# A change to a kernel

A Trainium2 kernel in raw Bass. Each change is traced through the code before it is run; then its result is given, and at the end why.

## The inputs

From the reference program:

~~~python
D_MODEL = 1024
BATCH = 1
SEQ = 256
DEPTH = 2
HEAD_DIM = 64
POOL_WIDTH = D_MODEL // 4
POOL_WINDOWS = (2, 4, 8, 16)
N_POOL_GROUPS = len(POOL_WINDOWS)
POOL_GC = POOL_WIDTH // N_POOL_GROUPS
ATTN_WIDTH = D_MODEL - POOL_WIDTH
N_ATTN_HEADS = ATTN_WIDTH // HEAD_DIM
DIL_PATTERNS = ((128, 1), (512, 4), (2048, 16))
HEADS_PER_PATTERN = N_ATTN_HEADS // len(DIL_PATTERNS)
ROT_DIM = HEAD_DIM // 4
ROPE_THETA = 500000.0
BLK = 128
D_FF = 4 * D_MODEL
PLE_DIM = 256
EPS = 1e-6
DEPTH_2 = 1
GRID_W = 64
CTX_LEN = 256
DN_HEADS = 4
DN_DK = 128
DN_DV = 128
DN_KEY = DN_HEADS * DN_DK
DN_VAL = DN_HEADS * DN_DV
DN_CONV = 3
CHUNK = 64
SC_WIDTH = 512
SC_CONV = 3
FN_GROUPS = 4
FN_GROUP_DIM = 128
FN_WIDTH = FN_GROUPS * FN_GROUP_DIM
N_BRANCH = 3
D_FF_2 = ((8 * D_MODEL // 3 + 255) // 256) * 256
IN_SIZES = (2 * DN_KEY + DN_VAL, DN_VAL, 4 * DN_HEADS, 3 * SC_WIDTH, FN_WIDTH)
N_IN = 2 * DN_KEY + DN_VAL + DN_VAL + 4 * DN_HEADS + 3 * SC_WIDTH + FN_WIDTH
def setup_inputs(seed=0):
    out = dict(first_inputs(seed))
    for name, value in second_inputs(seed + 1).items():
        if name != "x":
            out[name + "_2"] = value
    return out
def setup_inputs(seed=0):
    import zlib
    import numpy as np
    out = dict(_drawn_inputs(seed))
    spreads = {}
    factors = {'norm1': 4.89,
     'pool_scale': 5.317,
     'norm3': 200.0,
     'ctx_2': 34.408,
     'c_ctx_2': 52.512,
     'norm1_g_2': 6.743,
     'dn_onorm_g_2': 178.795,
     'b_gate_2': 8.0,
     'norm2_g_2': 64.0,
     'final_g_2': 28.112,
     'norm2': 7.203,
     'dn_a_log_2': 3.393,
     'dn_dt_bias_2': 3.375,
     'w_fn_out_2': 3.956}
    for name, (base, spread) in spreads.items():
        noise = np.random.default_rng([zlib.crc32(name.encode()), seed]).standard_normal(out[name].shape)
        drawn = base * np.exp(spread * noise) if base else spread * noise
        out[name] = jnp.asarray(drawn.astype(out[name].dtype))
    for name, factor in factors.items():
        out[name] = (out[name] * factor).astype(out[name].dtype)
    return out
~~~

## The kernel

This version passes the check below. Parts that the changes do not touch are left out, as marked.

~~~python
from contextlib import ExitStack
import numpy as np
import concourse.bass as bass
from concourse import mybir
F32 = mybir.dt.float32
F32R = mybir.dt.float32r
I32 = mybir.dt.int32
ALU = mybir.AluOpType
ACT = mybir.ActivationFunctionType
AX = mybir.AxisListType
P = 128
T = 256
# ... lines 13 to 15 left out
DEPTH = 2
HEAD = 64
# ... lines 18 to 20 left out
ROT = HEAD // 4
THETA = 500000.0
FF = 4096
FF2 = 2816
DN_H = 4
GRID_W = 64
# ... lines 27 to 32 stand in the diff
PI_A = 6.28125
PI_B = 0.0019350051879882812
PI_C = float(TWO_PI - PI_A - PI_B)
RAW = 4
PIECES = 4
CH = 2048
# ... lines 39 to 43 left out
SSQ2_AT = 3
LATE_MODS = 8
ROPE_MOVES = 16 * 4
def const_columns():
    at, out = 0, {}
    for name, width in (
# ... lines 50 to 56 stand in the diff
        at += width
    return out, at
def const_tables():
    cols, total = const_columns()
    a = np.zeros((P, total), np.float64)
    def put(name, v):
        s, w = cols[name]
        a[:, s:s + w] = v
    p = np.arange(P)[:, None]
    f = np.arange(P)[None, :]
    put("ident", p == f)
    put("ones", 1.0)
    half = ROT // 2
    inv = np.zeros((P, 1))
    for m in range(P):
        d = m % HEAD
        if d < ROT:
            inv[m, 0] = (-1.0 if d < half else 1.0) * np.float32(THETA) ** np.float32(-2.0 * (d % half) / ROT)
    put("inv_freq", inv)
# ... lines 76 to 78 left out
    mask = np.zeros((P, 3, 384))
    for g, (window, dil) in enumerate(GROUPS):
        for qt in range(TT):
            k = np.arange(P * (qt + 1))[None, :]
            dist = p + P * qt - k
            ok = (dist >= 0) & (dist % dil == 0) & (dist // dil <= window // dil)
            mask[:, g, P * qt:P * qt + k.size] = np.where(ok, 0.0, -BIG)
    put("mask", mask.reshape(P, -1))
    t = np.arange(T)
    cnt = np.zeros((P, 2, T))
    for i in range(2):
        for h in range(2):
            cnt[HEAD * h:HEAD * (h + 1), i] = 1.0 / np.minimum(t + 1, POOL_WINDOWS[2 * i + h])
    put("inv_cnt", cnt.reshape(P, -1))
    put("cum0", p <= f)
    put("cum1", p >= f)
    put("up0", np.where(f >= p, BIG, -BIG))
    put("up1", np.where(f <= p, BIG, -BIG))
# ... lines 97 to 106 stand in the diff
    ang = TWO_PI * ((p * f) % P) / P
    put("dft_ch", np.concatenate([np.cos(ang), np.sin(ang)], 1) / np.sqrt(P))
    return a.astype(np.float32)
LAYER_VECS = (("norm1", KT), ("norm2", KT), ("norm3", KT), ("pool_scale", 2))
LV = sum(n for _, n in LAYER_VECS)
TILE_A = (("final_norm", KT), ("norm1_g_2", KT), ("norm2_g_2", KT), ("final_g_2", KT),
# ... lines 113 to 115 left out
    out, at = {}, DEPTH * LV
# ... lines 117 to 138 left out
CTX_TOLD = dict(ba=1, ba2=1, sq=2, kn=2, rs=2, g=1, gcol=1, ecol_tok=2, bcol=1, tg=4,
                dl=0, el=4, A=4, P=2, T=2, XI=2, X=2 * LEVELS, Z=2 * (LEVELS - 1), N=2 * (LEVELS - 1), T2=2 * (LEVELS - 2),
                vb=4, kd=4, uw=4, vnew=2, state=4)
class Banks:
    def __init__(self, full, free):
        self.full, self.free = full, free
# ... lines 145 to 200 left out
    for at, entry in ((0, ("mod", 2 * j)), (1, ("mod", 2 * j + 1)), (1, ("modr", j)), (2, ("modc", j))):
# ... lines 202 to 212 left out
class Stream:
    def __init__(self):
        self.chunks, self.at, self.split, self.direct = [], {}, {}, {}
    def add(self, name, src, n=CH, direct=False):
        self.at[name] = len(self.chunks)
# ... lines 218 to 220 left out
    def slot(self, name):
# ... lines 222 to 226 left out
    def pieces(self, name, half=0):
# ... lines 228 to 232 left out
def two_blocks(nc, a, out):
    K, NK = const_columns()
    V, ROWS_A, NV = vec_columns()
    with ExitStack() as ctx:
# ... lines 237 to 239 left out
        def S(name):
            if name not in sems:
                sems[name] = ctx.enter_context(nc.semaphore(name))
            return sems[name]
# ... lines 244 to 270 left out
        ps = [ctx.enter_context(nc.psum_tensor(f"bank{b}", [P, 512], F32)) for b in range(8)]
# ... lines 272 to 287 left out
        def col(name, i=0, n=1):
            s = K[name][0] + i
            return kt[:, s:s + n]
        def vcol(name, i=0):
            return vec[:, V[name] + i:V[name] + i + 1]
        ident, ones = col("ident", 0, P), col("ones", 0, P)
        eps_col, lnq_col = col("eps"), col("ln_q")
        A = Arena()
# ... lines 296 to 302 left out
        g_A = A(4, 512)
        g_X = A(4, 512)
        g_T = A(4, 512)
# ... lines 306 to 392 left out
        def split_hi(act, name, halves=(0, 1)):
            n = st.width(name)
            for half in halves:
                slot = st.piece(name, half)
                if name == (0, 0) and half == 0:
                    act.wait_ge(S("first_half"), 16)
                elif name == (0, 0) or half == 0:
                    act.wait_ge(landed[st.slot(name)], st.loads(name))
# ... lines 401 to 403 left out
                nc.scalar.activation(whi[:, slot, 0:n], raw[:, st.slot(name), n * half:n * (half + 1)],
                                     ACT.Copy).then_inc(hi_ready, 1)
        def split_lo(dve, name, halves=(0, 1)):
            n = st.width(name)
            for half in halves:
                slot = st.piece(name, half)
                dve.wait_ge(hi_ready, st.pieces(name, half))
                nc.vector.tensor_tensor(wlo[:, slot, 0:n], raw[:, st.slot(name), n * half:n * (half + 1)],
                                        whi[:, slot, 0:n].bitcast(F32), ALU.subtract).then_inc(lo_ready, 1)
# ... lines 413 to 420 left out
        def project(pe, name, out_tile, kts, act_hi, act_lo, wait_act=None, first=True, last=True):
# ... lines 422 to 424 left out
            for half in range(2):
                slot = st.piece(name, half)
# ... lines 427 to 440 left out
        def project_wide(pe, name, two_banks, wait_act=None):
            for half in range(2):
                slot = st.piece(name, half)
# ... lines 444 to 459 left out
        def project_rows(pe, name, first_bank, hi, lo, first, last, half_way):
            for half in range(2):
                slot = st.piece(name, half)
# ... lines 463 to 481 left out
        def project_whole(pe, name, bank, act):
            pe.wait_ge(landed[st.slot(name)], st.loads(name))
# ... lines 484 to 489 left out
        def project_tokens(pe, name, bank):
            for half in range(2):
                slot = st.piece(name, half)
# ... lines 493 to 505 left out
        def all_heads(v):
            return v.unsqueeze(1).broadcast_to([P, DN_H, v.shape[1]])
        def h4(v):
            return v.rearrange("p (h n) -> p h n", h=DN_H)
        def pair(b):
            return ps[b][:, :].rearrange("p (m t) -> p m t", m=2)
        def chunk_of(g):
            return g // 2, g % 2
        class Delta:
            def __init__(self, small, sil, ktok, vtok, g_a, g_x, g_t, scr, g_kb, rs):
# ... lines 516 to 520 left out
                self.z_sm = small[:, 256:1280].rearrange("p (g n) -> p g n", g=2)
# ... lines 522 to 524 left out
                self.vb = flat[:, 2048:3072].rearrange("p (g n) -> p g n", g=2)
                self.kb = g_kb
                self.ktok, self.vtok, self.A, self.X, self.T, self.scr, self.rs = ktok, vtok, g_a, g_x, g_t, scr, rs
            def beta_of(self, g):
                d, n = chunk_of(g)
                return self.ba_beta[:, n, 4 * d:4 * d + 4]
# ... lines 531 to 548 stand in the diff
        def in_blocks(x, l):
            return x.rearrange("p (n s b) -> p n s b", s=2, b=1 << l)
# ... lines 551 to 557 stand in the diff
        ctx_tiles = [("k", 0), ("k", 1), ("v", 0), ("v", 1)]
        lat_tiles = [("q", 0), ("q", 1)] + ctx_tiles
        def conv_middle(x, b, tile):
            for m in range(2):
                ins = nc.scalar.activation(x[:, tile + m, :], ps[b][:, T * m:T * (m + 1)], ACT.Identity,
                                           scale=vcol("dn_conv_w_2", 12 + tile + m))
            return ins
        def conv_sides(dve, x, b, tile, row):
# ... lines 566 to 571 left out
            for m in range(2):
                y, z = view(x[:, tile + m, :]), view(ps[b][:, T * m:T * (m + 1)])
                ins = nc.vector.scalar_tensor_tensor(y[:, :, 0:row - 1], z[:, :, 1:row],
# ... lines 575 to 578 left out
        def ba_rows_sum(b, terms):
            for i, (k, x) in enumerate(terms):
                at, w = 32 * (i % 4), w_ba_row[:, 16 * k:16 * k + 32]
                mm = nc.tensor.matmul(ps[b][at:at + 32, 0:T], w, x, start=i < 4, stop=i >= len(terms) - 4,
                                      skip_group_check=True)
# ... lines 584 to 590 left out
        def act_ba_rows(act, part, rows):
            b = banks.wait_full(act, f"{part}_ba_rows")
            nc.scalar.activation(rows[:, 0:T], ps[b][:, 0:T], ACT.Copy).then_inc(banks.free[b], 1)
# ... lines 594 to 605 left out
        def pe_delta(pe, part, d_, take, fill):
            lat = part == "lat"
            told = lambda name, n: (S("dn_" + name), n + (CTX_TOLD[name] if lat else 0))
            C = lambda use: banks.claim(pe, f"{part}_{use}", take())
            F = banks.filled
            q_n, k_n, v_n, scr, z_sm = d_.q, d_.k, d_.v, d_.scr, d_.z_sm
            g_A, g_X, g_T = d_.A, d_.X, d_.T
            fill("ba")
            for i in range(4 if lat else 2):
                pe.wait_ge(*told("sq", i + 1))
                b = C(f"l2{i}")
                F(nc.tensor.matmul(ps[b][:, :], ones, scr[i % 2], start=True, stop=True), b)
            pe.wait_ge(*told("g", 1))
# ... lines 619 to 626 left out
            for n in range(TT):
                pe.wait_ge(*told("kn", 2))
# ... lines 629 to 639 left out
            def row_sums(g):
                d, n = chunk_of(g)
                pe.wait_ge(*told("tg", g + 1))
# ... lines 643 to 651 left out
            for i, g in enumerate(BY_CHUNK):
# ... lines 653 to 655 left out
                if d == 0:
                    b = C(f"kk{g}")
                    for hh in range(DN_H):
# ... lines 659 to 661 left out
                if lat and d == 0:
# ... lines 663 to 665 left out
                    for hh in range(DN_H):
                        mm = nc.tensor.matmul(ps[b][:, P * hh:P * (hh + 1)], k_n[:, hh, P * n:P * (n + 1)],
                                              q_n[:, hh, P * n:P * (n + 1)], start=True, stop=True)
                    F(mm, b)
                if not lat and i < 3:
                    row_sums(BY_CHUNK[i + 1])
                fill(f"T{i}")
            fill("P")
            for n in range(TT):
# ... lines 675 to 690 stand in the diff
                    pe.wait_ge(*told("Z", 2 * (lv - 1) + n + 1))
                    if lv > 1:
                        pe.wait_ge(*told("T2", 2 * (lv - 2) + n + 1))
                    else:
# ... lines 695 to 724 stand in the diff
            for step in range(2):
                for d in range(2):
                    g = group_of(d, step)
                    if lat or step == 1:
                        if step == 1:
                            pe.wait_ge(*told("state", d + 1))
                        elif lat:
                            pe.wait_ge(S("dn_state"), 4)
                        pe.wait_ge(*told("uw", 4))
                        b = C(f"ws{step}{d}")
                        for hh in range(DN_H):
                            mm = nc.tensor.matmul(ps[b][:, P * hh:P * (hh + 1)], h4(g_T[:, g, :])[:, hh, :],
                                                  state[:, d, hh, :], start=True, stop=True)
                        F(mm, b)
                for d in range(2):
                    g = group_of(d, step)
                    vnew = h4(g_A[:, g, :])
                    pe.wait_ge(*told("uw", 4))
                    if lat or step == 1:
                        ns += 1
                        pe.wait_ge(*told("vnew", ns))
# ... lines 746 to 756 left out
                    if step == 0 or not lat:
                        pe.wait_ge(*told("kd", 4))
# ... lines 759 to 780 left out
        def act_delta(act, part, d_, fill, settle=None):
            lat = part == "lat"
            told = lambda name, n: (S("dn_" + name), n + (CTX_TOLD[name] if lat else 0))
            W = lambda use: banks.wait_full(act, f"{part}_{use}")
            bank = lambda use: banks.bank(f"{part}_{use}")
            free = lambda ins, b: ins.then_inc(banks.free[b], 1)
            ktok, vtok, scr, rs = d_.ktok, d_.vtok, d_.scr, d_.rs
            g_A, g_X, g_T = d_.A, d_.X, d_.T
# ... lines 789 to 791 left out
            act.wait_ge(*told("ba", 1))
# ... lines 793 to 799 left out
            for i in range(4 if lat else 2):
                b = W(f"l2{i}")
                if i >= 1:
                    act.wait_ge(*(told("kn", i) if not lat else told("kn", i - 2) if i > 2 else (S("lat_qn"), i)))
# ... lines 804 to 812 left out
            act.wait_ge(*told("gcol", 1))
# ... lines 814 to 826 left out
            def decay(i):
# ... lines 828 to 832 left out
                for hh in range(DN_H):
                    ins = nc.scalar.activation(el[:, hh, :], ps[b][:, P * hh:P * (hh + 1)], ACT.Exp,
                                               bias=gcol[:, g, hh:hh + 1], scale=-1.0)
                free(ins, b)
# ... lines 837 to 839 left out
            for i, g in enumerate(BY_CHUNK):
                if lat:
                    b = W(f"grow{g}")
                    nc.scalar.activation(g_q[:, g, :], ps[b][:, :], ACT.Exp).then_inc(S("lat_egrow"), 1)
                    act.wait_ge(*told("dl", i + 1))
                    el = scr[1 + i % 2]
                    nc.scalar.activation(el, el, ACT.Exp, scale=-1.0).then_inc(S("dn_el"), 1)
                    act.wait_ge(S("lat_du"), i + 1)
                    nc.scalar.activation(g_dec[:, g, :], g_dec[:, g, :], ACT.Exp).then_inc(S("lat_eu"), 1)
                elif i < 3:
                    decay(i + 1)
# ... lines 851 to 857 stand in the diff
                for hh in range(DN_H):
                    ins = nc.scalar.activation(h4(to)[:, hh, :], of[:, hh, :], ACT.Copy, scale=cols[:, hh:hh + 1])
                return ins
            def keys_decayed(g):
                by_head(d_.kd[:, g, :], ktok[:, g % 2], kd_col[:, g, :]).then_inc(S("dn_kd"), 1)
            def values_rated(g):
                if g in (1, 2):
                    by_head(d_.kb[:, g % 2, :], ktok[:, g % 2], d_.bg_col[:, g, :])
                by_head(d_.vb[:, g % 2, :], vtok[:, g % 2], d_.beta_of(g))
                act.drain().then_inc(S("dn_vb"), 1)
            for lv in range(1, LEVELS):
                fill(f"z{lv}")
                if not lat and lv < 3:
                    keys_decayed(2 * lv - 2)
                    keys_decayed(2 * lv - 1)
                if not lat and 3 <= lv < 5:
                    act.wait_ge(*told("bcol", 1))
# ... lines 875 to 881 stand in the diff
                fill(f"x{lv}")
                fill(f"t{lv}")
            for g in range(4):
                b = W(f"u{g}")
                free(nc.scalar.activation(g_A[:, g, :], ps[b][:, :], ACT.Copy), b)
                if lat or g in (1, 2):
                    b = W(f"w{g}")
                    free(nc.scalar.activation(g_T[:, g, :], ps[b][:, :], ACT.Copy), b)
# ... lines 890 to 904 left out
        def dve_delta(dve, part, d_, fill):
            lat = part == "lat"
            told = lambda name, n: (S("dn_" + name), n + (CTX_TOLD[name] if lat else 0))
            W = lambda use: banks.wait_full(dve, f"{part}_{use}")
            bank = lambda use: banks.bank(f"{part}_{use}")
            free = lambda ins, b: ins.then_inc(banks.free[b], 1)
            sil, scr, rs, z_sm = d_.sil, d_.scr, d_.rs, d_.z_sm
            g_A, g_X, g_T = d_.A, d_.X, d_.T
            ba_beta, ba_g, ba_t1, ba_t2 = d_.ba_beta, d_.ba_g, d_.ba_t1, d_.ba_t2
            gcol, gtot, kd_col, bg_col, eg_col, et_col = d_.gcol, d_.gtot, d_.kd_col, d_.bg_col, d_.eg_col, d_.et_col
            beta_of, x_new, t_new = d_.beta_of, d_.x_new, d_.t_new
# ... lines 916 to 939 left out
            dve.wait_ge(*told("ba2", 1))
# ... lines 941 to 949 left out
            for i in range(nq):
                v = sil[:, first + 2 * i:first + 2 * i + 2, :]
                dve.wait_ge(*told("rs", i + 1))
# ... lines 953 to 957 left out
            both = ps[b][:, 0:32].rearrange("p (s g c) -> p s g c", s=2, g=4)
# ... lines 959 to 963 left out
            dve.wait_ge(*told("ecol_tok", 1))
# ... lines 965 to 968 left out
            def key_products(i, g):
                d, n = chunk_of(g)
                b = W(f"kk{n}")
                dve.wait_ge(*told("el", i + 1))
                for hh in range(DN_H):
                    one = slice(P * hh, P * (hh + 1))
                    ins = nc.vector.scalar_tensor_tensor(g_A[:, g, one], ps[b][:, one], beta_of(g)[:, hh:hh + 1],
                                                         scr[1 + i % 2][:, one], ALU.mult, ALU.mult)
                if d == 1:
                    free(ins, b)
                dve.drain().then_inc(S("dn_A"), 1)
            def sibling_parts(n):
                if n == 0:
# ... lines 982 to 991 stand in the diff
                if not lat:
                    if i == 0:
                        key_products(0, g)
                    if i < 3:
                        key_products(i + 1, BY_CHUNK[i + 1])
# ... lines 997 to 1002 left out
                free(nc.vector.tensor_tensor(h4(scr[0]), h4(ps[b][:, :]), per_head(gcol[:, g, :]), ALU.subtract), b)
                dve.drain()
                nc.vector.tensor_tensor(h4(scr[1 + i % 2]), h4(scr[0]), all_heads(col(f"lo{d}", 0, P)), ALU.max).then_inc(
                    S("dn_dl"), 1)
                nc.vector.tensor_tensor(h4(g_dec[:, g, :]), h4(scr[0]), all_heads(col(f"up{d}", 0, P)),
# ... lines 1008 to 1011 left out
                ins = nc.vector.tensor_tensor(g_dec[:, g, :], ps[b][:, :], g_dec[:, g, :], ALU.mult)
                if d == 1:
                    free(ins, b)
                dve.drain().then_inc(S("lat_attn"), 1)
                fill(f"T{i}")
            fill("P")
# ... lines 1018 to 1041 stand in the diff
                    if lv < LEVELS - 1:
                        inverse_t(lv, n)
                    if lat:
                        inverse_x(lv, n)
                fill(f"x{lv}")
                for n in range(0 if lat else TT):
# ... lines 1048 to 1052 left out
            for step in range(2):
                for d in range(2):
                    g = group_of(d, step)
                    if lat or step == 1:
                        b = W(f"ws{step}{d}")
                        dve.wait_ge(*told("uw", 4))
                        free(nc.vector.tensor_tensor(g_A[:, g, :], g_A[:, g, :], ps[b][:, :], ALU.subtract), b)
                        dve.drain().then_inc(S("dn_vnew"), 1)
                for d in range(2):
# ... lines 1062 to 1071 left out
                    if step == 0 or not lat:
# ... lines 1073 to 1076 left out
                        else:
                            nc.vector.tensor_tensor(st, st, per_head(et_col[:, g, :]), ALU.mult)
                            dve.drain()
                            free(nc.vector.tensor_tensor(st, st, h4(ps[b][:, :]), ALU.add), b)
# ... lines 1081 to 1083 left out
        def pool_delta(pool, part, d_):
            lat = part == "lat"
            told = lambda name, n: (S("dn_" + name), n + (CTX_TOLD[name] if lat else 0))
            g_v = nc.gpsimd
            g_A, g_X, g_T = d_.A, d_.X, d_.T
            pool.wait_ge(*(told("g", 1) if lat else told("kn", 1)))
            for g in range(4):
                d, n = chunk_of(g)
                rates = per_head(d_.ba_g[:, n, 4 * d:4 * d + 4])
                if lat:
                    ins = g_v.tensor_tensor(h4(g_X[:, g, :]), all_heads(col(f"cum{d}", 0, P)), rates, ALU.mult)
                else:
# ... lines 1096 to 1110 stand in the diff
                return
            pool.wait_ge(*told("ecol_tok", 2))
            pool.wait_ge(S("lat_qn"), 2)
            for g in range(4):
                d, n = chunk_of(g)
                pool.wait_ge(S("lat_egrow"), BY_CHUNK.index(g) + 1)
                g_v.tensor_tensor(h4(g_q[:, g, :]), tok(d_.q, n), h4(g_q[:, g, :]), ALU.mult).then_inc(
# ... lines 1118 to 1120 left out
            for g in range(4):
                d, n = chunk_of(g)
                g_v.tensor_tensor(h4(d_.kd[:, g, :]), d_.ktok[:, n], per_head(d_.kd_col[:, g, :]), ALU.mult).then_inc(
                    S("dn_kd"), 1)
            pool.wait_ge(*told("bcol", 1))
            for g in range(4):
                d, n = chunk_of(g)
                if g >= 2:
                    pool.wait_ge(*told("uw", g - 1))
# ... lines 1130 to 1178 left out
        A = Arena()
# ... lines 1180 to 1183 left out
        A = Arena(after_tables)
# ... lines 1185 to 1204 left out
        def _(pe):
# ... lines 1206 to 1213 left out
            def mod_chunk(i, take):
# ... lines 1215 to 1221 left out
                pe.wait_ge(landed[st.slot(name)], st.loads(name))
                for k in range(4):
                    mm = nc.tensor.matmul(ps[b][32 * k:32 * (k + 1), :], mod_cond[:, 4 * r + k, :],
                                          raw[:, st.slot(name), 512 * k:512 * (k + 1)], start=r == 0, stop=r == 1,
                                          skip_group_check=True)
# ... lines 1227 to 1249 left out
            for layer in range(DEPTH):
# ... lines 1251 to 1308 left out
                for kind, x in ATT[layer]:
# ... lines 1310 to 1317 left out
                    elif kind == "V":
# ... lines 1319 to 1322 left out
                        for i in range(2):
# ... lines 1324 to 1327 left out
                            nc.tensor.matmul(o[:, 0:T], vh[:, 0, :], pt[:, 0:T], start=True, stop=False,
                                             skip_group_check=True)
                            mm = nc.tensor.matmul(o[:, P:T], vh[:, 1, :], pt[:, T:T + P], start=False, stop=True,
                                                  skip_group_check=True)
# ... lines 1332 to 1433 left out
            for g in range(4):
# ... lines 1435 to 1437 left out
                nc.tensor.matmul(ps[b][:, P:T], fn_o[g // 2][:, g % 2, :], ch_sin, start=True, stop=False,
                                 skip_group_check=True)
            for g in range(4):
                b = banks.bank(f"fch{g}")
                full(nc.tensor.matmul(ps[b][0:1, P:T], fn_u[g // 2][:, g % 2, P:P + 1], ch_cos, start=False, stop=True,
                                      skip_group_check=True), b)
# ... lines 1444 to 1513 left out
        def _(act):
            full = lambda use: banks.wait_full(act, use)
            free = lambda ins, b: ins.then_inc(banks.free[b], 1)
            def mod_copy(j):
                act.wait_ge(direct_done, st.direct["mod", 2 * j + 1] + 1)
                nc.scalar.activation(rows_of(j), ps[banks.bank(f"mod{j}")][:, :], ACT.Copy).then_inc(S("mod_copied"), 1)
# ... lines 1520 to 1551 left out
            for layer in range(DEPTH):
# ... lines 1553 to 1588 left out
                nc.scalar.activation(phi[:, :, :], pair(b), ACT.Copy).then_inc(S("p_hi"), 1)
# ... lines 1590 to 1616 left out
                if layer == CTX_LAYER:
                    for c in range(2):
# ... lines 1619 to 1622 left out
                        for m in range(2):
                            k = 2 * c + m
                            ins = nc.scalar.activation(hc[:, k, :], ps[b][:, T * m:T * (m + 1)], ACT.Identity,
# ... lines 1626 to 1628 left out
                def values(c):
                    done(7 + c)
                    b = bank(f"v{c}")
                    for t in range(TT):
                        ins = nc.scalar.activation(v_t[:, t, 256 * c:256 * (c + 1)], ps[b][:, T * t:T * (t + 1)],
# ... lines 1634 to 1664 left out
                for kind, x in ATT[layer]:
# ... lines 1666 to 1672 left out
                    elif kind == "V":
                        b = W(f"pv{x}")
                        nc.scalar.activation(xhi[:, 2 + x, :], ps[b][:, 0:T], ACT.Copy).then_inc(S("cat_hi"), 1)
                    elif kind == "pool":
                        b = W("pool")
                        for i in range(2):
                            at = layer * LV + 24 + i
                            ins = nc.scalar.activation(xhi[:, i, :], ps[b][:, T * i:T * (i + 1)], ACT.Copy,
                                                       scale=vec[:, at:at + 1])
                        ins.then_inc(S("cat_hi"), 1)
# ... lines 1683 to 1697 left out
                def step():
# ... lines 1699 to 1712 left out
                    if kind == "up":
# ... lines 1714 to 1719 left out
                        nc.scalar.activation(yhi[:, 2 * (j % 2):2 * (j % 2) + 2, :], relu2[j % 2],
                                             ACT.Copy).then_inc(S("relu_hi"), 1)
# ... lines 1722 to 1774 left out
            rms(W("norm1"), T, 1.0 / D, rstd[:, :], bias=col("eps2")).then_inc(S("post_rstd"), 1)
# ... lines 1776 to 1834 left out
            for c in range(2):
                b = W(f"fpos{c}")
                nc.scalar.activation(yhi[:, 2 * c:2 * c + 2, :], pair(b), ACT.Copy).then_inc(S("branch_hi"), 1)
            for n, br in enumerate((2, 1, 0)):
                for c in range(4):
                    nxt(l + 1)
                    act.wait_ge(S("gate_sum"), 4 * n + c + 1)
                    for m in range(2):
                        k = 2 * c + m
                        ins = nc.scalar.activation(gate[:, k, :], gate[:, k, :], ACT.Sigmoid,
                                                   bias=vcol("b_gate_2", KT * br + k))
                    ins.then_inc(S("gate_sig"), 1)
                    if n == 2 and c == 3:
                        ln_exp_tables()
                    if n and c == 0:
                        src = (sc_y, o_n)[n - 1]
                        act.wait_ge(S("sc_done") if n == 1 else S("o_done"), 1)
                        for i in range(2):
                            nc.scalar.activation(yhi[:, 2 * i:2 * i + 2, :], src[:, 2 * i:2 * i + 2, :],
                                                 ACT.Copy).then_inc(S("branch_hi"), 1)
# ... lines 1855 to 1858 left out
            for k in range(KT):
                act.wait_ge(S("y_merged"), 8 + k // 2 + 1)
                nc.scalar.activation(xhi[:, k, :], merged[:, k, :], ACT.Copy).then_inc(S("merged_hi"), 1)
# ... lines 1862 to 1873 left out
            for j in range(FF2 // 256):
# ... lines 1875 to 1882 left out
                nc.scalar.activation(yhi[:, 2 * (j % 2):2 * (j % 2) + 2, :], ff_p[j % 2], ACT.Copy).then_inc(
# ... lines 1884 to 1906 left out
        def _(dve):
            v = nc.vector
            full = lambda use: banks.wait_full(dve, use)
            free = lambda ins, b: ins.then_inc(banks.free[b], 1)
            def squares(src, dst, out, name):
                v.tensor_tensor(dst, src, src, ALU.mult)
                dve.drain()
                v.tensor_reduce(out, dst.rearrange("p k t -> p t k"), AX.X, ALU.add).then_inc(S(name), 1)
            def modulated(src, gain, shift, name, act_name, before=0):
                for k in range(KT + 2):
# ... lines 1917 to 1919 left out
                    if k >= 2:
                        dve.wait_ge(S(name[1]), before + k - 1)
                        v.scalar_tensor_tensor(xlo[:, k - 2, :], mt[:, k - 2, :], shift(k - 2),
                                               xhi[:, k - 2, :].bitcast(F32), ALU.add,
                                               ALU.subtract).then_inc(S(act_name), 1)
# ... lines 1925 to 1975 left out
            for k in range(KT):
# ... lines 1977 to 1979 left out
                v.scalar_tensor_tensor(in_lo[k], ps[b][:, T * (k % 2):T * (k % 2 + 1)], vec[:, k:k + 1],
                                       in_hi[k].bitcast(F32), ALU.mult, ALU.subtract).then_inc(S("n1_act"), 1)
# ... lines 1982 to 1984 left out
            for layer in range(DEPTH):
# ... lines 1986 to 1990 left out
                def norm_lo(name, at, tiles=range(KT), hi=all_hi, lo=all_lo, before=0):
                    for k in tiles:
                        wait(name + "_hi", before + k + 1, KT)
                        v.scalar_tensor_tensor(lo[k], h[:, k, :], gain(at + k),
                                               hi[k].bitcast(F32), ALU.mult, ALU.subtract).then_inc(
# ... lines 1996 to 2020 left out
                def maxima(first, last):
                    for n in range(first, last):
# ... lines 2023 to 2027 left out
                        ins = v.tensor_tensor_reduce(prob[:, hd, P:384], ps[b][:, P:384], mask[:, P:384], 1.0, -3e38,
# ... lines 2029 to 2047 left out
                def weights(batch):
# ... lines 2049 to 2062 left out
                    for hd in heads(batch):
                        g, i = hd // HPG, hd % 2
                        for t in range(TT):
                            e = prob[:, hd, P * t:P * t + P * (t + 1)]
                            ins = v.tensor_scalar(e, e, fac[:, g, batch, i, t:t + 1], None, ALU.mult)
                        ins.then_inc(S("prob_ready"), 1)
# ... lines 2069 to 2095 left out
                if layer == CTX_LAYER:
                    for c in range(2, 4):
                        b = W(f"ctx{c}")
                        for m in range(2):
                            j = 2 * c + m
                            ins = v.tensor_scalar(hc[:, j, :], ps[b][:, T * m:T * (m + 1)], gains[:, 1, j:j + 1],
# ... lines 2102 to 2120 left out
                for kind, x in ATT[layer]:
# ... lines 2122 to 2134 left out
                    else:
                        b = bank("pool")
                        for i in range(2):
                            ins = v.scalar_tensor_tensor(xlo[:, i, :], ps[b][:, T * i:T * (i + 1)], gain(24 + i),
# ... lines 2139 to 2145 left out
                def step():
# ... lines 2147 to 2163 left out
                    if kind == "up":
# ... lines 2165 to 2177 left out
                        v.tensor_tensor(ylo[:, y2, :], relu2[j % 2], yhi[:, y2, :].bitcast(F32), ALU.subtract).then_inc(
# ... lines 2179 to 2310 left out
            def merged_lo(c):
                for k in (2 * c, 2 * c + 1):
                    dve.wait_ge(S("merged_hi"), k + 1)
                    v.tensor_tensor(xlo[:, k, :], merged[:, k, :], xhi[:, k, :].bitcast(F32), ALU.subtract).then_inc(
                        S("merged_act"), 1)
            for n in range(3):
                for c in range(4):
# ... lines 2318 to 2324 left out
                    if n and c == 0:
                        src = (sc_y, o_n)[n - 1]
                        for i in range(2):
                            dve.wait_ge(S("branch_hi"), 2 * n + i + 1)
                            s2 = slice(2 * i, 2 * i + 2)
                            v.tensor_tensor(ylo[:, s2, :], src[:, s2, :], yhi[:, s2, :].bitcast(F32),
                                            ALU.subtract).then_inc(S("branch_act"), 1)
# ... lines 2332 to 2510 left out
    rows = [np.asarray(inputs[n])[l] for l in range(DEPTH) for n, _ in LAYER_VECS]
# ... lines 2512 to 2522 left out
~~~

## The check

Each version is built for the chip and then run in the instruction-level simulator with its race detector on. The run must end, and the outputs must be finite and agree with the reference within bounds. A version can fail by a data race, a semaphore race, a deadlock, NaN or inf, wrong values, a read of memory that it has not written, or a refusal by the build. The simulator fills memory that was never written with NaN and refuses most reads of bytes that still belong to an earlier tile.

## Change 1, to the kernel above

~~~diff
--- before.py
+++ after.py
@@ -27,6 +27,8 @@
 EPS = 1e-6
 BIG = 1e30
 LEVELS = 7
+H = P // 2
+HALVES = (slice(0, H), slice(H, P))
 QSCALE = HEAD ** -0.5
 TWO_PI = 2.0 * np.pi
 MAGIC = 1.5 * 2.0 ** 23
@@ -50,7 +52,7 @@
         ("ident", P), ("ones", P), ("eps", 1), ("ln_q", 1), ("eps2", 1), ("even", 1), ("inv_freq", 1), ("pad", 1),
         ("mask", 3 * 384), ("inv_cnt", 2 * T),
         ("cum0", P), ("cum1", P), ("up0", P), ("up1", P), ("lo0", P), ("lo1", P), ("big", P),
-        ("sib", P * LEVELS),
+        ("sib", H * (LEVELS - 1)), ("idc", H),
         ("dft_cos", T), ("dft_nsin", T), ("dft_ch", 2 * P),
     ):
         out[name] = (at, width)
@@ -97,10 +99,12 @@
     put("lo0", np.where(f < p, -BIG, BIG))
     put("lo1", np.where(f > p, -BIG, BIG))
     put("big", np.where(f == p, BIG, 0.0))
-    sib = np.zeros((P, LEVELS, P))
-    for l in range(LEVELS):
-        sib[:, l] = (p >> (l + 1) == f >> (l + 1)) & (p >> l != f >> l)
+    sib = np.zeros((P, LEVELS - 1, H))
+    pc, fc = p % H, f[:, 0:H]
+    for l in range(LEVELS - 1):
+        sib[:, l] = (pc >> (l + 1) == fc >> (l + 1)) & (pc >> l != fc >> l)
     put("sib", sib.reshape(P, -1))
+    put("idc", pc == fc)
     ang = TWO_PI * ((p * t[None, :]) % T) / T
     put("dft_cos", np.cos(ang) / np.sqrt(T))
     put("dft_nsin", np.where(p == 0, (-1.0) ** t[None, :], -np.sin(ang)) / np.sqrt(T))
@@ -531,18 +535,24 @@
             def x_slot(self, g):
                 d, n = chunk_of(g)
                 return self.X[:, 2 * (1 - d) + n, :]
+            def x_off(self, n):
+                return self.X[:, n, 256:512]
             def x_new(self, n, l):
-                return woven(self.X[:, n, :], 1024, l)
-            def x_new_of(self, n, hh, l):
-                return woven(h4(self.X[:, n, :])[:, hh, :], 1024, l, P)
+                return woven(own(self.X[:, n, :]), 1024, l, 256)
+            def x_new_of(self, n, hh, l, rows):
+                return woven(of_head(self.X[:, n, :], hh)[rows, :], 1024, l, H)
             def t_new(self, n, l):
-                return woven(self.T[:, n, :], 1024, l)
-            def t_new_of(self, n, hh, l):
-                return woven(h4(self.T[:, n, :])[:, hh, :], 1024, l, P)
+                return woven(own(self.T[:, n, :]), 1024, l, 256)
+            def t_new_of(self, n, hh, l, rows):
+                return woven(of_head(self.T[:, n, :], hh)[rows, :], 1024, l, H)
             def rest(self, x, n):
-                return bass.AP(x.tensor, x[:, 2 + n, :].offset, [x[:, 0, :].ap[0], [2, 256], [1 - 1024, 2]])
+                return bass.AP(x.tensor, x[:, 2 + n, :].offset, [x[:, 0, :].ap[0], [H, DN_H], [2, H // 2], [1 - 1024, 2]])
             def other(self, x, n):
-                return bass.AP(x.tensor, x[:, n, :].offset, [x[:, n, :].ap[0], [P, DN_H], [2, 64], [1025, 2]])
+                return bass.AP(x.tensor, x[:, n, :].offset, [x[:, n, :].ap[0], [H, DN_H], [2, H // 2], [1025, 2]])
+        def own(x):
+            return x[:, 0:256]
+        def of_head(x, hh):
+            return x[:, H * hh:H * (hh + 1)]
         def woven(first, step, l, n=512):
             return bass.AP(first.tensor, first.offset,
                            [first.ap[0], [2 << l, n >> (l + 1)], [step + (1 << l), 2], [1, 1 << l]])
@@ -551,7 +561,11 @@
         def in_pairs(x):
             return x.rearrange("p (n s) -> p n s", s=2)
         def per_pair(m):
-            return m.rearrange("p (n s) -> p n s", s=2).unsqueeze(1).broadcast_to([P, DN_H, 64, 2])
+            return m.rearrange("p (n s) -> p n s", s=2).unsqueeze(1).broadcast_to([P, DN_H, H // 2, 2])
+        def pairs_of(x):
+            return own(x).rearrange("p (h n s) -> p h n s", h=DN_H, s=2)
+        def own_heads(x):
+            return own(x).rearrange("p (h n) -> p h n", h=DN_H)
         def tok(x, n):
             return x[:, :, P * n:P * (n + 1)]
         conv_names = {"q": 0, "k": 4, "v": 8}
@@ -675,16 +689,22 @@
                 pe.wait_ge(*told("P", n + 1))
                 b = C(f"x0{n}")
                 for hh in range(DN_H):
-                    mm = nc.tensor.transpose(ps[b][:, P * hh:P * (hh + 1)], h4(g_A[:, 2 + n, :])[:, hh, :], ident)
+                    for rows in HALVES:
+                        mm = nc.tensor.matmul(of_head(ps[b], hh)[rows, :], of_head(g_A[:, 2 + n, :], hh)[rows, :],
+                                              ident[rows, rows], start=True, stop=True)
                 F(mm, b)
             fill("x0")
             for lv in range(1, LEVELS):
                 for n in range(TT):
                     pe.wait_ge(*told("X", 2 * (lv - 1) + n + 1))
                     b = C(f"z{lv}{n}")
+                    across = lv == LEVELS - 1
                     for hh in range(DN_H):
-                        mm = nc.tensor.matmul(ps[b][:, P * hh:P * (hh + 1)], h4(g_A[:, n, :])[:, hh, :],
-                                              d_.x_new_of(n, hh, lv), start=True, stop=True)
+                        for half in range(2):
+                            rows, to = HALVES[half], HALVES[1 - half if across else half]
+                            x = of_head(g_X[:, n + 2 * half, :], hh)[rows, :] if across else d_.x_new_of(n, hh, lv, rows)
+                            mm = nc.tensor.matmul(of_head(ps[b], hh)[to, :], h4(g_A[:, n, :])[rows, hh, to], x,
+                                                  start=True, stop=True)
                     F(mm, b)
                 fill(f"z{lv}")
                 for n in range(TT):
@@ -695,30 +715,52 @@
                         pe.wait_ge(*told("T", n + 1))
                     b = C(f"xz{lv}{n}")
                     for hh in range(DN_H):
-                        mm = nc.tensor.matmul(ps[b][:, P * hh:P * (hh + 1)], h4(z_sm[:, n, :])[:, hh, :],
-                                              d_.t_new_of(n, hh, lv), start=True, stop=True)
+                        for half in range(2):
+                            rows, to = HALVES[half], HALVES[1 - half if across else half]
+                            t = of_head(g_T[:, n + 2 * half, :], hh)[rows, :] if across else d_.t_new_of(n, hh, lv, rows)
+                            mm = nc.tensor.matmul(of_head(ps[b], hh)[to, :], of_head(z_sm[:, n, :], hh)[rows, :], t,
+                                                  start=True, stop=True)
                     F(mm, b)
                 fill(f"x{lv}")
                 for n in range(TT):
                     pe.wait_ge(*told("N", 2 * (lv - 1) + n + 1))
                     b = C(f"t{lv}{n}")
                     for hh in range(DN_H):
-                        mm = nc.tensor.transpose(ps[b][:, P * hh:P * (hh + 1)], h4(g_A[:, 2 + n, :])[:, hh, :], ident)
+                        for half in range(2):
+                            rows, to = HALVES[half], HALVES[1 - half if across else half]
+                            mm = nc.tensor.matmul(of_head(ps[b], hh)[to, :], of_head(g_A[:, 2 + n, :], hh)[rows, :],
+                                                  ident[rows, rows], start=True, stop=True)
                     F(mm, b)
                 fill(f"t{lv}")
             for g in range(4):
                 pe.wait_ge(*told("X", 2 * LEVELS))
                 pe.wait_ge(*told("vb", g + 1))
+                d, n = chunk_of(g)
+                mixed = 1 - d
+                below, into = HALVES[1 - mixed], HALVES[mixed]
+                vb, kb, x, off = h4(d_.vb[:, g % 2, :]), h4(d_.kb[:, g % 2, :]), d_.x_slot(g), d_.x_off(n)
                 b = C(f"u{g}")
                 for hh in range(DN_H):
-                    mm = nc.tensor.matmul(ps[b][:, P * hh:P * (hh + 1)], h4(d_.x_slot(g))[:, hh, :],
-                                          h4(d_.vb[:, g % 2, :])[:, hh, :], start=True, stop=True)
+                    for half in (mixed, 1 - mixed):
+                        rows = HALVES[half]
+                        mm = nc.tensor.matmul(ps[b][rows, P * hh:P * (hh + 1)], of_head(x, hh)[rows, :], vb[rows, hh, :],
+                                              start=True, stop=half != mixed, skip_group_check=True)
+                for hh in range(DN_H):
+                    mm = nc.tensor.matmul(ps[b][into, P * hh:P * (hh + 1)], of_head(off, hh)[below, :], vb[below, hh, :],
+                                          start=False, stop=True, skip_group_check=True)
                 F(mm, b)
                 if lat or g in (1, 2):
                     b = C(f"w{g}")
                     for hh in range(DN_H):
-                        mm = nc.tensor.matmul(ps[b][:, P * hh:P * (hh + 1)], h4(d_.kb[:, g % 2, :])[:, hh, :],
-                                              h4(d_.x_slot(g))[:, hh, :], start=True, stop=True)
+                        for half in (mixed, 1 - mixed):
+                            rows = HALVES[half]
+                            at = P * hh + H * half
+                            mm = nc.tensor.matmul(ps[b][:, at:at + H], kb[rows, hh, :], of_head(x, hh)[rows, :],
+                                                  start=True, stop=half != mixed, skip_group_check=True)
+                    for hh in range(DN_H):
+                        at = P * hh + H * mixed
+                        mm = nc.tensor.matmul(ps[b][:, at:at + H], kb[below, hh, :], of_head(off, hh)[below, :],
+                                              start=False, stop=True, skip_group_check=True)
                     F(mm, b)
                 fill(f"u{g}")
             ns = 0
@@ -851,7 +893,7 @@
                 fill(f"T{i}")
             fill("P")
             for n in range(TT):
-                nc.scalar.activation(d_.rest(g_X, n), per_pair(ident), ACT.Copy).then_inc(S("dn_XI"), 1)
+                nc.scalar.activation(d_.rest(g_X, n), per_pair(col("idc", 0, H)), ACT.Copy).then_inc(S("dn_XI"), 1)
             fill("end")
             fill("x0")
             def by_head(to, of, cols):
@@ -875,7 +917,7 @@
                     values_rated(lv - 3)
                 for n in range(TT):
                     b = W(f"xz{lv}{n}")
-                    ins = nc.scalar.activation(g_A[:, 2 + n, :], ps[b][:, :], ACT.Copy)
+                    ins = nc.scalar.activation(own(g_A[:, 2 + n, :]), own(ps[b]), ACT.Copy)
                     if lv == LEVELS - 1:
                         free(ins, b)
                     act.drain().then_inc(S("dn_N"), 1)
@@ -982,10 +1024,11 @@
                     dve.wait_ge(S("ctx_rest"), 1)
                 nc.vector.tensor_tensor(g_A[:, n, :], g_A[:, n, :], g_A[:, 2 + n, :], ALU.add)
                 dve.drain()
-                nc.vector.tensor_tensor(h4(g_A[:, 2 + n, :]), h4(g_A[:, n, :]), all_heads(col("sib", 0, P)), ALU.mult)
+                for rows in HALVES:
+                    nc.vector.tensor_tensor(own_heads(g_A[:, 2 + n, :])[rows], h4(g_A[:, n, :])[rows, :, rows],
+                                            all_heads(col("sib", 0, H))[rows], ALU.mult)
                 dve.drain().then_inc(S("dn_P"), 1)
-                nc.vector.tensor_tensor(d_.other(g_T, n), per_pair(ident),
-                                        g_A[:, 2 + n, :].rearrange("p (h n s) -> p h n s", h=DN_H, s=2), ALU.subtract)
+                nc.vector.tensor_tensor(d_.other(g_T, n), per_pair(col("idc", 0, H)), pairs_of(g_A[:, 2 + n, :]), ALU.subtract)
                 dve.drain().then_inc(S("dn_T"), 1)
             for i, g in enumerate(BY_CHUNK):
                 d, n = chunk_of(g)
@@ -1018,24 +1061,32 @@
             for n in range(TT):
                 b = W(f"x0{n}")
                 dve.wait_ge(*told("XI", n + 1))
-                free(nc.vector.tensor_tensor(d_.other(g_X, n), per_pair(ident), ps[b][:, :].rearrange("p (h n s) -> p h n s", h=DN_H, s=2),
+                free(nc.vector.tensor_tensor(d_.other(g_X, n), per_pair(col("idc", 0, H)), pairs_of(ps[b]),
                                              ALU.subtract), b)
                 dve.drain().then_inc(S("dn_X"), 1)
             fill("x0")
             def inverse_t(lv, n):
                 b = bank(f"xz{lv}{n}")
                 dve.wait_ge(*told("N", 2 * (lv - 1) + n + 1))
-                free(nc.vector.tensor_tensor(t_new(n, lv), t_new(n, lv), in_blocks(ps[b][:, :], lv), ALU.subtract), b)
+                free(nc.vector.tensor_tensor(t_new(n, lv), t_new(n, lv), in_blocks(own(ps[b]), lv), ALU.subtract), b)
                 dve.drain().then_inc(S("dn_T2"), 1)
             def inverse_x(lv, n):
                 b = W(f"t{lv}{n}")
-                free(nc.vector.tensor_tensor(x_new(n, lv), x_new(n, lv), in_blocks(ps[b][:, :], lv), ALU.subtract), b)
+                if lv == LEVELS - 1:
+                    ins = nc.vector.tensor_scalar(d_.x_off(n), own(ps[b]), -1.0, None, ALU.mult)
+                else:
+                    ins = nc.vector.tensor_tensor(x_new(n, lv), x_new(n, lv), in_blocks(own(ps[b]), lv), ALU.subtract)
+                free(ins, b)
                 dve.drain().then_inc(S("dn_X"), 1)
             for lv in range(1, LEVELS):
                 for n in range(TT):
                     b = W(f"z{lv}{n}")
-                    free(nc.vector.tensor_tensor(h4(z_sm[:, n, :]), h4(ps[b][:, :]), all_heads(col("sib", P * lv, P)),
-                                                 ALU.mult), b)
+                    if lv == LEVELS - 1:
+                        ins = nc.vector.tensor_copy(own(z_sm[:, n, :]), own(ps[b]))
+                    else:
+                        ins = nc.vector.tensor_tensor(own_heads(z_sm[:, n, :]), own_heads(ps[b]),
+                                                      all_heads(col("sib", H * lv, H)), ALU.mult)
+                    free(ins, b)
                     dve.drain().then_inc(S("dn_Z"), 1)
                 fill(f"z{lv}")
                 for n in range(TT):
@@ -1096,15 +1147,16 @@
                     ins = g_v.tensor_tensor(h4(g_X[:, g, :]), all_heads(col("big", 0, P)), rates, ALU.add)
                 ins.then_inc(S("dn_tg"), 1)
             for n in range(TT):
-                g_v.tensor_copy(d_.rest(g_T, n), per_pair(ident))
+                g_v.tensor_copy(d_.rest(g_T, n), per_pair(col("idc", 0, H)))
             for n in range(TT if lat else 0):
                 pool.wait_ge(*told("A", 2 * n + 2))
                 g_v.tensor_tensor(g_A[:, n, :], g_A[:, n, :], g_A[:, 2 + n, :], ALU.add)
                 pool.drain()
-                g_v.tensor_tensor(h4(g_A[:, 2 + n, :]), h4(g_A[:, n, :]), all_heads(col("sib", 0, P)), ALU.mult)
+                for rows in HALVES:
+                    g_v.tensor_tensor(own_heads(g_A[:, 2 + n, :])[rows], h4(g_A[:, n, :])[rows, :, rows],
+                                      all_heads(col("sib", 0, H))[rows], ALU.mult)
                 pool.drain().then_inc(S("dn_P"), 1)
-                g_v.tensor_tensor(d_.other(g_T, n), per_pair(ident),
-                                  g_A[:, 2 + n, :].rearrange("p (h n s) -> p h n s", h=DN_H, s=2), ALU.subtract)
+                g_v.tensor_tensor(d_.other(g_T, n), per_pair(col("idc", 0, H)), pairs_of(g_A[:, 2 + n, :]), ALU.subtract)
                 pool.drain().then_inc(S("dn_T"), 1)
             if not lat:
                 pool.drain().then_inc(S("ctx_rest"), 1)
~~~

### Trace

1. The hunks, in order.
 - Constants: `H` = 64 and `HALVES` are new. `sib` becomes 6 levels x 64 columns, and `idc` is 64 columns.
 - `Delta`: `woven`, `rest` and `other` go to 64 columns per head. `x_off(n)` is columns 256:512 of X slot n.
 - Helpers: `own`, `of_head`, `pairs_of`, `own_heads`.
 - PE `x0`, `z`, `xz`, `t`: two 64x64 products per head, with halves crossed at lv 6.
 - PE `u`, `w`: own-half products, then products with the off block.
 - ACT, DVE and Pool: narrower copies and masks. At lv 6 there is a plain copy for z, and a -1 scaling into `x_off`.

2. Constant widths. `sib` goes from 128*7 = 896 to 64*6 = 384 and `idc` adds 64, so the table shrinks by 448 columns. `col("sib", H * lv, H)` at lv 5 reads 320:384, which is inside. Lv 6 takes the `tensor_copy` branch and reads no mask. `idc` is `pc == fc`, shape 128x64, an identity in each half. This closes.

3. Do the hand-built patterns stay inside their slots? `woven(own(...), 1024, l, 256)` at l=5 gives [64, 4], [1024+32, 2], [1, 32]. Even blocks sit in slot n and odd blocks in slot 2+n, and the last column is 192+32+31 = 255. At l=1 it gives [4, 64], [1026, 2], [1, 2], again ending at 255. `rest` gives even columns in slot 2+n and odd ones in slot n, and `other` gives the complement. Together they write all 256 own columns of both slots. The partition count in `rest` and `other` is full, and `x_new_of(..., rows)` carries `first.ap[0]` and the offset of the sliced rows. Every column read is therefore written.

4. Initial masks. `own_heads(g_A[:, 2 + n, :])[rows]` takes `h4(g_A[:, n, :])[rows, :, rows]`, giving shape 64 x 4 x 64 on both sides. Each diagonal half keeps only its level-0 siblings. Input and output start at the same partition (0 or 64), so no quadrant mismatch arises. The two half instructions touch disjoint partitions, and the following drain carries `dn_P`. On Pool, too, a drain stands before the two half instructions and one after them. This closes.

5. Middle levels, lv=1 to 5. For half 1, `rows = to = 64:128`. The stationary operand is A[64:128, 64:128], the moving operand is X's rows 64:128, and the output is partitions 64:128 of `of_head(ps[b], hh)`. At lv=3, hh=2, the columns are 128:192. All K are 64, and the start partitions 0 and 64 are legal. Each product has start and stop both true, and nothing accumulates, so a later start clearing bits harms no data. The two row tiles write different quadrants.

6. Does lv 6 cross the halves correctly? For half 1, z reads A[64:128, 0:64] and slot 2+n (direction 0), and writes Z to partitions 0:64: C^T Q^-T. The xz product for half 0 takes Z rows 0:64 against T slot n (direction 0) and writes partitions 64:128: Q^-1 C P^-1. The `t` product for half 1 transposes that into partitions 0:64. DVE negates it into `x_off(n)`. For d=0, `mixed` = 1 and `below` = 0:64, so u reads `off` rows 0:64 and adds into output rows 64:128. The algebra and the indices agree. The mirrored case d=1 has `mixed` = 0 and reads rows 64:128.

7. Is `x_off` ready before u? The lv-6 `inverse_x` ends in `dve.drain().then_inc(S("dn_X"), 1)`. The total is 2 at x0 plus 2 for each of 6 levels = 14. `pe.wait_ge(*told("X", 2 * LEVELS))` asks for 14, plus 14 for lat. Columns 256:512 are written whole, on 128 partitions. The same wait covers the reads.

8. Now u's flags, for g=0 (d=0, n=0, mixed=1). The first loop issues, in bank b:
 - hh=0: rows 64:128, columns 0:128, `start=True`, `stop=False`; then rows 0:64, columns 0:128, `start=True`.
 - hh=1: rows 64:128, columns 128:256, `start=True`; and so on to hh=3, columns 384:512.
 The Trainium skill's PSUM page says a `first_mm` product clears the written bits of the whole 2 KiB bank over the quadrants it writes, whichever columns it names, and leaves the data. So in quadrants 2 and 3, the start of hh=1 clears the bits of columns 0:128, hh=2 clears those of 128:256, and hh=3 clears those of 256:384. After the loop only columns 384:512 have bits set there.

9. The second u loop issues `start=False` into rows 64:128. For hh=0, the bits of columns 0:128 are clear, so the product overwrites X[64:128]^T V[64:128] with only the off-block term. The same happens for hh=1 and hh=2. Only hh=3 adds. Could the order of the halves rescue it? No: starting the mixed half first inside a head does not stop the next head's start in the same quadrants. `skip_group_check=True` removes the group check's objection and leaves the bits unchanged.

10. w, for g=1 (d=0, mixed=1). Here each output is `ps[b][:, at:at + H]`, all four quadrants. For hh=0 the mixed columns 64:128 start, then columns 0:64 start and clear them at once. At hh=3, columns 448:512 start and then 384:448 start. When the loop ends only 384:448 has bits. The second loop writes 64:128, 192:256, 320:384 and 448:512, all with clear bits, so all four heads lose their own-half term.

11. Does another start order appear in the passing code to contradict this? `ba_rows_sum` starts once per 32-row quadrant, and `pv` starts only its first product `o[:, 0:T]` and continues with `start=False`. In `fch` the printed order starts columns P:T and then continues those columns. None relies on bits surviving another start in the same quadrants.

12. A second look at w: its two halves use row tiles 0:64 and 64:128 and write the same bank and quadrants back to back. The PSUM page names a collision for different row tiles on the chip. Whether the simulator flags two products on one in-order PE queue is not shown, so this is possible rather than certain.

13. Consequence. ACT copies u into `g_A` and w into `g_T`, and these give vnew, the state and the outputs. The overwritten data are finite, so no NaN follows. Half of the tokens in most heads lose their main term, which is far beyond rounding. The fault is met on every schedule, from the first ctx `u0` onward. The collision of step 12 ranks below it. The forecast is a run that finishes with wrong values, from the cleared bits in `u` and `w`.

Verdict before the run: it gives wrong values (chance of passing: 5 in 100).

### Result

The version failed with a data race.

~~~text
PsumBankConflict: PSUM bank conflict (core 0): PE WRITE(bank4) and the earlier PE WRITE(bank4) both use PSUM bank 4, partitions 64-95, and nothing orders them: the earlier instruction is PE instruction #4106 and engine PE is only synchronized with PE instructions through #4051. PSUM collision: two Tensor Engine matmuls from different row tiles (stationary operands at SBUF partitions 64 and 0, tiling mode 64x64) write the same PSUM bank quadrant (partitions 64-127 and 64-127) without ordering. The PE array runs different row tiles of one tiling mode concurrently; on trn2 this is NRT error 1004 (PSUM_COLLISION) at 4 or more fp32 columns per matmul and silently wrong sums at 1-2 columns.
Prior Instruction I-4825 :  PE Matmult out=[dt.float32@bank4_set+33152:[[512, 64], [1, 128]]] in=[dt.float32@arena_set+1440640:[[22400, 64], [1, 128]], dt.float32@arena_set+1447104:[[22400, 64], [1, 64]]] start_tensor_calc=True stop_tensor_calc=False tile_size=(64, 64) tile_position=(64, 64) 
Current Instruction I-4827 :  PE Matmult out=[dt.float32@bank4_set+32768:[[512, 64], [1, 128]]] in=[dt.float32@arena_set+6656:[[22400, 64], [1, 128]], dt.float32@arena_set+12544:[[22400, 64], [1, 64]]] start_tensor_calc=False stop_tensor_calc=True tile_size=(64, 64) tile_position=(0, 64) 
~~~

## Trying a fix

The message names two `u0` products. I-4825 is the last own-half product of rows 64:128: row tile 64, `start=True`, head 3 at 33152 = 64*512 + 384. I-4827 is the first off-block product: row tile 0, `start=False`, head 0 at 32768. Both write bank 4, partitions 64-127, and queue order does not order row tiles. The added loop over `of_head(off, hh)[below, :]` sets it off. `w` has the collision of step 12, and steps 8 to 10 show cleared bits in both. A repair must sum both halves inside one product of 128 rows, because waits alone would leave the bits cleared. DVE therefore has to assemble each final X as two 128-row column parts, with zeros in the empty block; the 64x64 levels stay.

~~~diff
--- before.py
+++ after.py
@@ -536,6 +536,7 @@
                 d, n = chunk_of(g)
                 return self.X[:, 2 * (1 - d) + n, :]
-            def x_off(self, n):
-                return self.X[:, n, 256:512]
+            def x_part(self, g, hh, half):
+                at = 256 * half + H * hh
+                return self.x_slot(g)[:, at:at + H]
             def x_new(self, n, l):
                 return woven(own(self.X[:, n, :]), 1024, l, 256)
@@ -736,30 +737,18 @@
                 pe.wait_ge(*told("X", 2 * LEVELS))
                 pe.wait_ge(*told("vb", g + 1))
-                d, n = chunk_of(g)
-                mixed = 1 - d
-                below, into = HALVES[1 - mixed], HALVES[mixed]
-                vb, kb, x, off = h4(d_.vb[:, g % 2, :]), h4(d_.kb[:, g % 2, :]), d_.x_slot(g), d_.x_off(n)
+                vb, kb = h4(d_.vb[:, g % 2, :]), h4(d_.kb[:, g % 2, :])
                 b = C(f"u{g}")
                 for hh in range(DN_H):
-                    for half in (mixed, 1 - mixed):
-                        rows = HALVES[half]
-                        mm = nc.tensor.matmul(ps[b][rows, P * hh:P * (hh + 1)], of_head(x, hh)[rows, :], vb[rows, hh, :],
-                                              start=True, stop=half != mixed, skip_group_check=True)
-                for hh in range(DN_H):
-                    mm = nc.tensor.matmul(ps[b][into, P * hh:P * (hh + 1)], of_head(off, hh)[below, :], vb[below, hh, :],
-                                          start=False, stop=True, skip_group_check=True)
+                    for half in range(2):
+                        mm = nc.tensor.matmul(ps[b][HALVES[half], P * hh:P * (hh + 1)], d_.x_part(g, hh, half),
+                                              vb[:, hh, :], start=True, stop=True)
                 F(mm, b)
                 if lat or g in (1, 2):
                     b = C(f"w{g}")
                     for hh in range(DN_H):
-                        for half in (mixed, 1 - mixed):
-                            rows = HALVES[half]
+                        for half in range(2):
                             at = P * hh + H * half
-                            mm = nc.tensor.matmul(ps[b][:, at:at + H], kb[rows, hh, :], of_head(x, hh)[rows, :],
-                                                  start=True, stop=half != mixed, skip_group_check=True)
-                    for hh in range(DN_H):
-                        at = P * hh + H * mixed
-                        mm = nc.tensor.matmul(ps[b][:, at:at + H], kb[below, hh, :], of_head(off, hh)[below, :],
-                                              start=False, stop=True, skip_group_check=True)
+                            mm = nc.tensor.matmul(ps[b][:, at:at + H], kb[:, hh, :], d_.x_part(g, hh, half),
+                                                  start=True, stop=True)
                     F(mm, b)
                 fill(f"u{g}")
@@ -1074,5 +1063,12 @@
                 b = W(f"t{lv}{n}")
                 if lv == LEVELS - 1:
-                    ins = nc.vector.tensor_scalar(d_.x_off(n), own(ps[b]), -1.0, None, ALU.mult)
+                    lo, hi = HALVES
+                    for s in (n, 2 + n):
+                        nc.vector.tensor_copy(g_X[hi, s, 256:512], g_X[hi, s, 0:256])
+                    dve.drain()
+                    nc.vector.tensor_scalar(g_X[lo, 2 + n, 256:512], ps[b][lo, 0:256], -1.0, None, ALU.mult)
+                    nc.vector.tensor_scalar(g_X[hi, 2 + n, 0:256], ps[b][hi, 0:256], 0.0, None, ALU.mult)
+                    nc.vector.tensor_scalar(g_X[lo, n, 256:512], ps[b][lo, 0:256], 0.0, None, ALU.mult)
+                    ins = nc.vector.tensor_scalar(g_X[hi, n, 0:256], ps[b][hi, 0:256], -1.0, None, ALU.mult)
                 else:
                     ins = nc.vector.tensor_tensor(x_new(n, lv), x_new(n, lv), in_blocks(own(ps[b]), lv), ALU.subtract)
~~~

Every `u` and `w` product now reads 128 rows, so all use one row tile, and each starts and stops alone: no collision and no bit to lose. The old halves are overwritten only after the `t6` bank is full, which follows the level 6 reads of X. The `dn_X` count stays 14. Columns 256:512 of slots 2 and 3 are newly used, and a left-out reader there is the main risk, followed by a further fault of the change that the collision hid. Chance of passing: 74 in 100.

The patched version passed the check.

The run confirms that the collision is gone and that no later fault stops this check; the patched version was not run on a chip. The patch cures the fault: one product sums both halves, and no `start=False` is left in `u` or `w`. It gives up 64-row products there and multiplies zeros. No single hunk was tested alone. The name `u0` is inferred: the message prints no use name, rows 64:128 allow g=0 or g=1, and g=0 comes first with the same products. The words "must sum" and "has to assemble" were too strong: the two row tiles could instead write separate banks, with the off-block terms added afterwards by DVE, which would avoid both faults.

## Why change 1 failed

The deciding rule is in the message and in the Trainium skill's PSUM page: two TensorE writes from different row tiles of one tiling mode may not meet unordered in one bank and quadrant, even at disjoint columns, and program order does not count. Before the change each `u` and `w` product read all 128 partitions, so one row tile wrote the bank. A chip is harmed too: the error comes at four or more columns, and `u` has 128.

The trace in hindsight. Step 12 went wrong. It named the row-tile collision but called it "possible rather than certain", because the simulator's treatment of "two products on one in-order PE queue" was "not shown". The PSUM page states that such writes raise the error, and the check includes a race detector. The step also confined the question to `w`.

Step 6 had already traced `off` rows 0:64 into output rows 64:128 in `u`, and step 9 followed the same products, yet neither compared row tiles there. Setting `of_head(off, hh)[below, :]` beside `of_head(x, hh)[rows, :]`, both writing `into`, would have shown it. Step 13 therefore ranked the faults the wrong way round.

The cleared-bit fault of steps 8 to 10 follows from the same page, but no run showed it, because the conflict stopped the check first. The patched version lacks it: every `u` and `w` product has `start=True`, and none continues another's sum.

To carry over. When a matmul is split along its contraction into row tiles, of 32 or 64 rows, list for each product the stationary operand's start partition beside its output bank and quadrants. Two row tiles of one tiling mode that meet there need an ordering, whatever columns they write.
